# A change to a kernel

A Trainium2 kernel in Tile. Each change is traced through the code before it is run; then its result is given, and at the end why.

## The inputs

From the reference program:

~~~python
D_MODEL = 1024
BATCH = 1
SEQ = 2048
DEPTH = 1
N_MIXERS = 3
EPS = 1e-6
CONV_WIDTH = 3
E_CONV = 2 * D_MODEL
HEAD_DIM = 64
ATT_HEADS = D_MODEL // HEAD_DIM
E_ATT = ATT_HEADS * HEAD_DIM
DILATION_PATTERNS = ((128, 1), (512, 4), (2048, 16))
N_DIL_GROUPS = len(DILATION_PATTERNS)
ATT_BLOCK = 128
REL_BUCKETS = 32
REL_MAX_DIST = 2048
NEG_INF = -1e30
E_SSM = D_MODEL
SSM_GROUP = 16
SSM_GROUPS = E_SSM // SSM_GROUP
SSM_STATE = 64
DT_MIN = 0.001
DT_MAX = 0.1
kernel_name = 'hybrid_conv_dilattn_s5_adaln_trunk'
_drawn_inputs = setup_inputs
def setup_inputs(seed: int = 0) -> dict:
    key = jax.random.key(seed)
    ks = iter(jax.random.split(key, 64))
    def nrm(shape, scale):
        return jax.random.normal(next(ks), shape, jnp.float32) * scale
    D = D_MODEL
    inp = {}
    inp['x'] = nrm((BATCH, SEQ, D), 1.0)
    inp['c'] = nrm((BATCH, D), 1.0)
    inp['rel_bias'] = nrm((REL_BUCKETS, N_DIL_GROUPS * ATT_HEADS), 0.1)
    inp['final_g'] = 1.0 + nrm((D,), 0.01)
    def ada(prefix):
        inp[prefix + 'ada_w'] = nrm((D, 3 * D), 0.5 * D ** -0.5)
        inp[prefix + 'ada_b'] = nrm((3 * D,), 0.01)
    def conv_layer(prefix):
        ada(prefix)
        inp[prefix + 'w_in'] = nrm((D, 4 * E_CONV), D ** -0.5)
        inp[prefix + 'conv_w'] = nrm((CONV_WIDTH, E_CONV), CONV_WIDTH ** -0.5)
        inp[prefix + 'conv_b'] = nrm((E_CONV,), 0.01)
        inp[prefix + 'w_out'] = nrm((E_CONV, D), E_CONV ** -0.5)
    conv_layer('l0_')
    ada('l1_')
    inp['l1_w_in'] = nrm((D, (3 * N_DIL_GROUPS + 1) * E_ATT), D ** -0.5)
    inp['l1_w_out'] = nrm((E_ATT, D), E_ATT ** -0.5)
    ada('l2_')
    inp['l2_w_in'] = nrm((D, 2 * E_SSM), D ** -0.5)
    inp['l2_log_dt'] = jax.random.uniform(next(ks), (SSM_GROUPS,), jnp.float32, math.log(DT_MIN), math.log(DT_MAX))
    inp['l2_lambda_re'] = -0.5 + nrm((SSM_GROUPS, SSM_STATE), 0.01)
    inp['l2_lambda_im'] = math.pi * jnp.arange(SSM_STATE, dtype=jnp.float32)[None, :] + nrm((SSM_GROUPS, SSM_STATE), 0.01)
    inp['l2_b_re'] = nrm((SSM_GROUPS, SSM_STATE, SSM_GROUP), (2 * SSM_GROUP) ** -0.5)
    inp['l2_b_im'] = nrm((SSM_GROUPS, SSM_STATE, SSM_GROUP), (2 * SSM_GROUP) ** -0.5)
    inp['l2_c_re'] = nrm((SSM_GROUPS, SSM_GROUP, SSM_STATE), SSM_STATE ** -0.5)
    inp['l2_c_im'] = nrm((SSM_GROUPS, SSM_GROUP, SSM_STATE), SSM_STATE ** -0.5)
    inp['l2_d_skip'] = nrm((E_SSM,), 1.0)
    inp['l2_w_glu'] = nrm((E_SSM, E_SSM), E_SSM ** -0.5)
    inp['l2_b_glu'] = nrm((E_SSM,), 0.01)
    inp['l2_w_out'] = nrm((E_SSM, D), E_SSM ** -0.5)
    conv_layer('l3_')
    return inp
def setup_inputs(seed=0):
    import zlib
    import numpy as np
    out = dict(_drawn_inputs(seed))
    spreads = {}
    factors = {'final_g': 35.599, 'l0_ada_b': 5.339, 'l0_conv_b': 26.422}
    for name, (base, spread) in spreads.items():
        noise = np.random.default_rng([zlib.crc32(name.encode()), seed]).standard_normal(out[name].shape)
        drawn = base * np.exp(spread * noise) if base else spread * noise
        out[name] = jnp.asarray(drawn.astype(out[name].dtype))
    for name, factor in factors.items():
        out[name] = (out[name] * factor).astype(out[name].dtype)
    return out
~~~

## The kernel

This version passes the check below. Lines that stand in the diff are not repeated here, as marked.

~~~python
from contextlib import ExitStack
import concourse.bass as bass
import concourse.tile as tile
from concourse import mybir
from concourse.masks import make_identity
from concourse._compat import with_exitstack
F32 = mybir.dt.float32
F32R = mybir.dt.float32r
AF = mybir.ActivationFunctionType
ALU = mybir.AluOpType
P = 128
EPS = 1e-6
@with_exitstack
def trunk_kernel(ctx: ExitStack, tc: tile.TileContext, x, c, final_g, ada_w, ada_b,
                 w_in, conv_w, conv_b, w_out, out):
    nc = tc.nc
    S, D = x.shape
# ... lines 18 to 50 stand in the diff
    nc.scalar.activation(sc, c_sb, AF.Silu)
    ident = const.tile([P, P], F32, name="ident")
    make_identity(nc, ident)
    ones = const.tile([P, P], F32, name="ones")
    nc.vector.memset(ones, 1.0)
    ones_r = const.tile([P, P], F32R, name="ones_r")
    nc.vector.tensor_copy(ones_r, ones)
    nhalf = const.tile([P, 1], F32, name="nhalf")
    nc.vector.memset(nhalf, -0.5)
    tails = const.tile([P, NJ, CW - 1], F32, name="tails")
    nc.vector.memset(tails, 0.0)
    scale1 = const.tile([P, KD], F32, name="scale1")
# ... lines 63 to 74 stand in the diff
        nc.gpsimd.tensor_scalar(ms, ss[:, 0:1], ss[:, 1:2], EPS, ALU.add, ALU.add)
        rs = small.tile([P, 1], F32, name="rs", tag="rs")
        nc.gpsimd.tensor_tensor(rs, ms, nhalf, ALU.pow)
# ... lines 78 to 193 stand in the diff
            nc.tensor.transpose(ps[:, j * (CW + 1):(j + 1) * (CW + 1)], rs[j // KD][:CW + 1, i * P:(i + 1) * P],
# ... lines 195 to 474 stand in the diff
    nc = _bacc.Bacc("TRN2", target_bir_lowering=False, num_devices=1)
    args = [nc.dram_tensor(f"in_{n}_dram", shapes[n], F32, kind="ExternalInput").ap() for n in _INS]
    args[0] = args[0].rearrange("b s d -> (b s) d")
    o = nc.dram_tensor("out_0_dram", shapes['x'], F32, kind="ExternalOutput").ap()
    with tile.TileContext(nc) as tc:
        trunk_kernel(tc, *args, o.rearrange("b s d -> (b s) d"))
    return nc
def kernel(**inputs):
    import numpy as _np
    from concourse.bass_utils import run_bass_kernel_spmd as _run
    arrays = {n: _np.ascontiguousarray(inputs[n]) for n in _INS}
    nc = build({n: a.shape for n, a in arrays.items()})
    r = _run(nc, [{f"in_{n}_dram": a for n, a in arrays.items()}], core_ids=[0])
    return r.results[0]["out_0_dram"]
~~~

## The check

Each version is built for the chip and then run in the instruction-level simulator with its race detector on. The run must end, and the outputs must be finite and agree with the reference within bounds. A version can fail by a data race, a semaphore race, a deadlock, NaN or inf, wrong values, a read of memory that it has not written, or a refusal by the build. The simulator fills memory that was never written with NaN and refuses most reads of bytes that still belong to an earlier tile. Tile gives a tile its slot at its first write; tiles of one tag take their slots in the order in which the code first writes them, while other ready work may be reordered; a deadlock over slots is found when the kernel is built.

## Change 1, to the kernel above

~~~diff
--- before.py
+++ after.py
@@ -18,33 +18,31 @@
     E = w_out.shape[0]
     CW = conv_w.shape[0]
     KD = D // P
+    KH = KD // 2
     NJ = E // P
     CH = 512
     NH = 2
     SH = S // NH
-    NC = SH // CH
-    NT = SH // P
     ST = CH // P
+    NG = 2 * NJ
     U, GC, GB, Z = range(4)
-    QS = (Z, U, GC, GB)
     const = ctx.enter_context(tc.tile_pool(name="const", bufs=1))
-    hpool = ctx.enter_context(tc.tile_pool(name="hpool", bufs=NC * KD))
-    accp = ctx.enter_context(tc.tile_pool(name="accp", bufs=NT))
-    wpool = ctx.enter_context(tc.tile_pool(name="wpool", bufs=5))
+    opp = ctx.enter_context(tc.tile_pool(name="opp", bufs=32))
+    wp = ctx.enter_context(tc.tile_pool(name="wp", bufs=6))
     rawp = ctx.enter_context(tc.tile_pool(name="rawp", bufs=4))
-    wop = ctx.enter_context(tc.tile_pool(name="wop", bufs=2))
-    yp = ctx.enter_context(tc.tile_pool(name="yp", bufs=2))
-    elp = ctx.enter_context(tc.tile_pool(name="elp", bufs=8))
+    sp = ctx.enter_context(tc.tile_pool(name="sp", bufs=4))
+    elp = ctx.enter_context(tc.tile_pool(name="elp", bufs=11))
     small = ctx.enter_context(tc.tile_pool(name="small", bufs=4))
     psum = ctx.enter_context(tc.tile_pool(name="psum", bufs=8, space=bass.MemoryType.PSUM))
+    dram = ctx.enter_context(tc.tile_pool(name="dram", bufs=1, space=bass.MemoryType.DRAM))
     def bank():
         return psum.tile([P, 512], F32, name="ps", tag="ps")
     def raw(name="raw"):
         return rawp.tile([P, D], F32, name=name, tag="raw")
     def el(name):
         return elp.tile([P, CH + CW - 1], F32, name=name, tag="el")
-    def acc_slot(name):
-        return accp.tile([P, D], F32, name=name, tag="acc")
+    def op(name, dt=F32R):
+        return opp.tile([P, 2, CH], dt, name=name, tag="op")
     c_sb = const.tile([P, KD], F32, name="c_sb")
     nc.sync.dma_start(c_sb, c.rearrange("b (p r) -> (b p) r", p=P))
     sc = const.tile([P, KD], F32, name="sc")
@@ -63,12 +61,14 @@
     shift = const.tile([P, KD], F32, name="shift")
     gate = const.tile([P, D], F32, name="gate")
     cpar = const.tile([P, NJ, CW + 1], F32, name="cpar")
+    y_d = dram.tile([NJ, P, S], F32, name="y_d")
+    h_d = dram.tile([2, KD, P, CH], F32, name="h_d")
+    op_d = dram.tile([7, KH, P, 2, CH], F32, name="op_d")
     def warm_up(ps, a, n):
         for _ in range(n):
             nc.tensor.matmul(ps[:, :a.shape[1]], lhsT=a[:, :P], rhs=a, start=True, stop=True)
     def square_sum(ss, src, h):
-        cols = slice(h * 512, (h + 1) * 512)
-        nc.scalar.activation(el("sq")[:, :512], src[:, cols], AF.Square, scale=float(D) ** -0.5,
+        nc.scalar.activation(el("sq")[:, :512], src, AF.Square, scale=float(D) ** -0.5,
                              accum_out=ss[:, h:h + 1])
     def rstd(ss):
         ms = small.tile([P, 1], F32, name="ms", tag="ms")
@@ -78,116 +78,85 @@
         return rs
     def sums():
         return small.tile([P, 2], F32, name="ss", tag="ss")
-    def token_rows(hf, t):
-        return slice(hf * SH + t * P, hf * SH + (t + 1) * P)
-    def load_x(hf, ci, slot):
+    def load_x(ci):
         xs = []
         for t in range(ci * ST, (ci + 1) * ST):
-            a = slot("xn")
-            nc.sync.dma_start(a, x[token_rows(hf, t), :])
+            a = op("xn", F32)
+            nc.sync.dma_start(a.rearrange("p h n -> p (h n)"), x[t * P:(t + 1) * P, :])
             xs.append(a)
         return xs
-    def norm_x(xs, on_vector):
-        for i, a in enumerate(xs):
-            ss = sums()
-            for h in range(2):
-                square_sum(ss, a, h)
-            rs = rstd(ss)
-            if i < on_vector:
-                nc.vector.tensor_scalar_mul(a, a, rs)
-            else:
-                nc.scalar.activation(a, a, AF.Copy, scale=rs)
-    def turn_x(xns, k, ts=range(ST), tp=None):
-        tp = bank() if tp is None else tp
-        for t in ts:
-            nc.tensor.transpose(tp[:, t * P:(t + 1) * P], xns[t][:, k * P:(k + 1) * P], ident)
+    def norm_x(a):
+        ss = sums()
+        for h in range(2):
+            square_sum(ss, a[:, h], h)
+        nc.vector.tensor_scalar_mul(a, a, rstd(ss))
+    def turn_x(xns, k):
+        tp = bank()
+        for t, a in enumerate(xns):
+            nc.tensor.transpose(tp[:, t * P:(t + 1) * P], a[:, k // KH, k % KH * P:(k % KH + 1) * P], ident)
         return tp
-    def make_h(tp, k, on_scalar=False, sub=nc.gpsimd.tensor_sub):
-        h = el("h")[:, :CH]
-        hh = hpool.tile([P, CH], F32R, name="hh", tag="hh")
-        hl = hpool.tile([P, CH], F32R, name="hl", tag="hl")
-        for a in (hh, h) if on_scalar else (h,):
-            nc.scalar.activation(a, tp, AF.Identity, bias=shift[:, k:k + 1], scale=scale1[:, k:k + 1])
-        if not on_scalar:
-            nc.vector.tensor_copy(hh, h)
-        sub(hl, h, hh.bitcast(F32))
-        return hh, hl
-    def make_hs(xns, ks, subs=(nc.gpsimd.tensor_sub,)):
-        return [make_h(turn_x(xns, k), k, sub=subs[k % len(subs)]) for k in ks]
+    def make_h(a, tp, k):
+        nc.scalar.activation(a, tp, AF.Identity, bias=shift[:, k:k + 1], scale=scale1[:, k:k + 1])
+    def split(src, hi, lo, eng):
+        nc.scalar.copy(hi, src)
+        eng.tensor_sub(lo, src, hi.bitcast(F32))
+    def split_op(src, eng=nc.vector):
+        t = op("b")
+        split(src, t[:, 0], t[:, 1], eng)
+        return t
     ada_v = ada_w.rearrange("(p r) (t n) -> p r t n", p=P, t=3)
-    ada_n = [0]
-    def ada_slot():
-        ada_n[0] += 1
-        return yp.tile([P, 1024], F32, name="ada", tag=("yh", "yl")[ada_n[0] % 2])
-    MK = KD // 2
-    def mod_start(cols, t0, nt, tag):
-        m = wop.tile([P, nt, cols.stop - cols.start], F32, name="mod", tag=tag)
+    MC = 2 * P
+    AR = 2
+    def mod_start(k):
+        m = sp.tile([P, 2, MC], F32, name="mod", tag="sp")
         nc.vector.memset(m, 0.0)
-        nc.sync.dma_start(m[0:1], ada_b.rearrange("(o t n) -> o t n", o=1, t=3)[:, t0:t0 + nt, cols])
+        nc.sync.dma_start(m[0:1], ada_b.rearrange("(o t n) -> o t n", o=1, t=3)[:, 0:2, k * P:k * P + MC])
         return m
-    R = 1024 // (2 * P)
     def load_ada(k):
         tiles = []
-        for r0 in range(0, KD, R):
-            a = ada_slot().rearrange("p (r t n) -> p r t n", r=R, t=2)
+        for r in range(0, KD, AR):
+            a = op("ada", F32).rearrange("p r (t n) -> p r t n", t=2)
             for t in range(2):
-                nc.sync.dma_start(a[:, :, t, :], ada_v[:, r0:r0 + R, t, k * P:(k + 1) * P])
+                nc.sync.dma_start(a[:, :, t, :], ada_v[:, r:r + AR, t, k * P:k * P + MC])
             tiles.append(a)
-        return [tiles[r // R][:, r % R] for r in range(KD)]
-    def mod_cols(mods, k):
-        return mods[k // MK][:, :, k % MK * P:(k % MK + 1) * P]
-    def mod_sum(m, ada):
-        for r, a in enumerate(ada):
-            nc.vector.scalar_tensor_tensor(m, a, sc[:, r:r + 1], m, ALU.mult, ALU.add)
+        return tiles
+    def mod_sum(m, tiles):
+        for i, a in enumerate(tiles):
+            for r in range(AR):
+                nc.vector.scalar_tensor_tensor(m, a[:, r], sc[:, i * AR + r:i * AR + r + 1], m, ALU.mult, ALU.add)
     def mod_turn(m, k):
         ps = bank()
         for t in range(2):
-            nc.tensor.matmul(ps[:, t:t + 1], lhsT=m[:, t], rhs=ones[:, 0:1], start=True, stop=True)
-        mod_done(ps, k)
-    def mod_done(ps, k):
+            nc.tensor.matmul(ps[:, t:t + 1], lhsT=m[:, t, k % 2 * P:(k % 2 + 1) * P], rhs=ones[:, 0:1],
+                             start=True, stop=True)
         nc.scalar.copy(shift[:, k:k + 1], ps[:, 0:1])
         nc.scalar.add(scale1[:, k:k + 1], ps[:, 1:2], 1.0)
-    def mod_product(m, ada, rows):
-        ps = bank()
-        row = ps[0:1, 0:2 * P].rearrange("p (t n) -> p t n", t=2)
-        todo = [(sc[:, r:r + 1], ada[r]) for r in rows] + [(ones[:, 0:1], m)]
-        for n, (a, b) in enumerate(todo):
-            nc.tensor.matmul(row, lhsT=a, rhs=b, start=n == 0, stop=n == len(todo) - 1)
-        return row
-    def mod_product_turn(row, k):
-        sb = el("row")[0:1, 0:2 * P]
-        nc.scalar.copy(sb.rearrange("p (t n) -> p t n", t=2), row)
-        ps = bank()
-        for t in range(2):
-            nc.tensor.transpose(ps[:, t:t + 1], sb[:, t * P:(t + 1) * P], ident[0:1, 0:1])
-        mod_done(ps, k)
-    def gate_sum(m, rows):
-        for r in rows:
-            a = raw()
+    def make_gate():
+        m = op("gate_m", F32).rearrange("p h n -> p (h n)")
+        nc.vector.memset(m, 0.0)
+        nc.sync.dma_start(m[0:1], ada_b.rearrange("(o t n) -> o t n", o=1, t=3)[:, 2, :])
+        for r in range(KD):
+            a = op("ada_g", F32).rearrange("p h n -> p (h n)")
             nc.sync.dma_start(a, ada_v[:, r, 2, :])
             nc.vector.scalar_tensor_tensor(m, a, sc[:, r:r + 1], m, ALU.mult, ALU.add)
-    def gate_parts(m):
-        hi = wop.tile([P, D], F32R, name="m_hi", tag="wo_hi")
-        lo = wop.tile([P, D], F32R, name="m_lo", tag="wo_lo")
-        nc.scalar.copy(hi, m)
-        nc.gpsimd.tensor_sub(lo, m, hi.bitcast(F32))
-        return hi, lo
-    def spread_gate(parts):
+            yield
+        parts = [op("m_part").rearrange("p h n -> p (h n)") for _ in range(2)]
+        split(m, *parts, nc.vector)
+        yield
         for h in range(2):
             ps = bank()
             for n, a in enumerate(parts):
                 nc.tensor.matmul(ps, lhsT=ones_r, rhs=a[:, h * 512:(h + 1) * 512], start=n == 0, stop=n == 1)
             nc.scalar.copy(gate[:, h * 512:(h + 1) * 512], ps)
-    def load_conv():
+            yield
+    def make_conv():
         rs = []
         for h in range(E // D):
-            r = acc_slot("conv")
+            r = raw("conv")
             cols = slice(h * D, (h + 1) * D)
             nc.sync.dma_start(r[0:CW, :], conv_w[:, cols])
             nc.sync.dma_start(r[CW:CW + 1, :], conv_b[cols].unsqueeze(0))
             rs.append(r)
-        return rs
-    def turn_conv(rs):
         ps = bank()
         for j in range(NJ):
             i = j % KD
@@ -195,280 +164,365 @@
                                 ident[:CW + 1, :CW + 1])
         nc.vector.tensor_copy(cpar.rearrange("p j w -> p (j w)"), ps[:, :NJ * (CW + 1)])
     w_view = w_in.rearrange("(k p) (q j n) -> p k q j n", p=P, q=4, j=NJ)
-    def split(src, hi, lo, eng):
-        nc.scalar.copy(hi, src)
-        eng.tensor_sub(lo, src, hi.bitcast(F32))
-    class KWeights:
-        def __init__(self, j, qs, pool, tags):
-            self.j, self.qs = j, qs
-            self.n = len(qs) * P
-            self.raw = raw()[:, :2 * self.n]
-            self.parts = [pool.tile([P, 2 * self.n], F32R, name="w", tag=tag) for tag in tags]
-        def cols(self, k):
-            return slice(k % 2 * self.n, (k % 2 + 1) * self.n)
-        def load(self, k):
-            qs = self.qs
-            nc.sync.dma_start(self.raw[:, self.cols(k)].rearrange("p (q n) -> p q n", q=len(qs)),
-                              w_view[:, k, qs.start:qs.stop:qs.step, self.j, :])
-        def split(self, k, eng):
-            cols = self.cols(k)
-            split(self.raw[:, cols], *[t[:, cols] for t in self.parts], eng)
-        def at(self, k, q):
-            i = k % 2 * len(self.qs) + self.qs.index(q)
-            return [t[:, i * P:(i + 1) * P] for t in self.parts]
-    w_todo = []
-    w_ready = {}
-    def w_ahead(n=1):
-        for _ in range(min(n, len(w_todo))):
-            j, q = w_todo.pop(0)
-            r = raw()
-            nc.sync.dma_start(r.rearrange("p (k n) -> p k n", k=KD), w_view[:, :, q, j, :])
-            w_ready[j, q] = [wpool.tile([P, KD * P], F32R, name=tag, tag=tag) for tag in ("w_hi", "w_lo")]
-            split(r, *w_ready[j, q], nc.vector)
-    def w_by_q(j, q):
-        while (j, q) not in w_ready:
-            w_ahead()
-        parts = w_ready[j, q]
-        def at(k):
-            return [t[:, k * P:(k + 1) * P] for t in parts]
-        return at
-    def load_wo(j):
-        r = raw()
-        nc.sync.dma_start(r, w_out[j * P:(j + 1) * P, :])
-        nc.vector.tensor_mul(r, r, gate)
-        hi = wop.tile([P, D], F32R, name="wo_hi", tag="wo_hi")
-        lo = wop.tile([P, D], F32R, name="wo_lo", tag="wo_lo")
-        nc.scalar.copy(hi, r)
-        nc.gpsimd.tensor_sub(lo, r, hi.bitcast(F32))
-        return hi, lo
-    def mm_in(banks, w, hs, k):
-        hi, lo = w
-        for a, i in ((lo, 0), (hi, 0), (hi, 1)):
-            for ps, h in zip(banks, hs):
-                nc.tensor.matmul(ps, lhsT=a, rhs=h[k][i], start=(k == 0 and a is lo),
-                                 stop=(k == KD - 1 and i == 1))
+    OPERAND = {1: "A11", 2: "A12", 3: "S4", 4: "A22", 5: "S1", 6: "S2", 7: "S3"}
+    def rows(g):
+        return [(q, g // 2) for q in ((GC, GB) if g % 2 else (Z, U))]
+    class Weights:
+        def __init__(self, g, n=2):
+            self.a = []
+            for q, j in rows(g)[:n]:
+                r = raw()
+                nc.sync.dma_start(r.rearrange("p (k n) -> p k n", k=KD), w_view[:, :, q, j, :])
+                self.a.append([r[:, h * CH:(h + 1) * CH] for h in range(2)])
+            self.s = {}
+        def sum(self, name):
+            if name[0] == "A":
+                return self.a[int(name[1]) - 1][int(name[2]) - 1]
+            if name in self.s:
+                return self.s[name]
+            (a11, a12), (a21, a22) = self.a
+            if name == "S1":
+                d = sp.tile([P, CH], F32, name="s1", tag="sp")
+                nc.gpsimd.tensor_add(d, a21, a22)
+            elif name == "S2":
+                s1 = self.sum("S1")
+                d = sp.tile([P, CH], F32, name="s2", tag="sp")
+                nc.gpsimd.tensor_sub(d, s1, a11)
+            elif name == "S3":
+                d = a21
+                nc.gpsimd.tensor_sub(d, a11, a21)
+            else:
+                d = self.sum("S2")
+                nc.gpsimd.tensor_sub(d, a12, d)
+            self.s[name] = d
+            return d
+        def operand(self, p):
+            t = wp.tile([P, 2, CH], F32R, name="w", tag="w")
+            split(self.sum(OPERAND[p]), t[:, 0], t[:, 1], nc.vector)
+            return t
     PASSES = ((1, 0), (0, 0), (0, 1))
-    def mm_in_k(banks, ws, h, k, passes=PASSES):
-        for part, i in passes:
-            for ps, w in zip(banks, ws):
-                nc.tensor.matmul(ps, lhsT=w[part], rhs=h[k][i], start=(k == 0 and part == 1),
-                                 stop=(k == KD - 1 and i == 1))
+    def product(ps, w, b, first, last):
+        for k in range(KH):
+            for n, (i, m) in enumerate(PASSES):
+                nc.tensor.matmul(ps, lhsT=w[:, i, k * P:(k + 1) * P], rhs=b[k][:, m],
+                                 start=first and k == 0 and n == 0, stop=k == KH - 1 and n == 2,
+                                 skip_group_check=True)
     class Mixer:
-        def __init__(self, j):
-            self.j = j
-            self.sz, self.v, self.t = {}, {}, {}
-            self.yh = None
-        def take(self, q, ci, ps):
+        def __init__(self, hf, j):
+            self.hf, self.j = hf, j
+            self.sz, self.v, self.gc, self.gb = {}, {}, {}, {}
+        def finish(self):
             j = self.j
-            if q == Z:
-                self.sz[ci] = el("sz")[:, :CH]
-                nc.scalar.activation(self.sz[ci], ps, AF.Silu)
-            elif q == U:
-                self.v[ci] = el("v")
-                nc.scalar.copy(self.v[ci][:, 2:], ps)
-            elif q == GC:
+            for ci in range(2):
                 v = self.v[ci]
-                nc.vector.tensor_mul(v[:, 2:], ps, v[:, 2:])
-                nc.gpsimd.tensor_copy(v[:, 0:2], tails[:, j, :])
-                nc.gpsimd.tensor_copy(tails[:, j, :], v[:, CH:CH + 2])
+                left = tails[:, j, :] if ci == 0 else self.v[0][:, CH:CH + 2]
+                nc.gpsimd.tensor_copy(v[:, 0:2], left)
                 t = el("t")[:, :CH]
                 nc.scalar.activation(t, v[:, 2:], AF.Identity, bias=cpar[:, j, 3:4], scale=cpar[:, j, 2:3])
                 for w in (1, 0):
                     nc.vector.scalar_tensor_tensor(t, v[:, w:CH + w], cpar[:, j, w:w + 1], t, ALU.mult, ALU.add)
                 nc.gpsimd.tensor_mul(t, t, self.sz[ci])
-                self.t[ci] = t
+                nc.vector.tensor_mul(t, t, self.gb[ci])
+                r0 = self.hf * SH + ci * CH
+                nc.sync.dma_start(y_d[j, :, r0:r0 + CH], t)
+                yield
+            nc.gpsimd.tensor_copy(tails[:, j, :], self.v[1][:, CH:CH + 2])
+    mixers = {}
+    def mixer(hf, g):
+        if (hf, g // 2) not in mixers:
+            mixers[hf, g // 2] = Mixer(hf, g // 2)
+        return mixers[hf, g // 2]
+    class Pair:
+        def __init__(self, hf, g):
+            self.g, self.mx = g, mixer(hf, g)
+            self.ps = {}
+        def target(self, p):
+            name = {1: "A", 2: "A", 6: "B", 7: "D", 4: "D", 5: "C", 3: "C"}[p]
+            first = name not in self.ps
+            if first:
+                self.ps[name] = bank()
+            return self.ps[name], first
+        def run(self, p, w, bops):
+            ps, first = self.target(p)
+            product(ps, w, bops[p], first, True)
+            self.take(p, ps)
+        def keep_p1(self, a, eng=None):
+            self.u = a
+            (eng or nc.scalar.copy)(a, self.ps["A"])
+        def take_c11(self, a=None):
+            mx, ps = self.mx, self.ps["A"]
+            if self.g % 2 == 0:
+                mx.sz[0] = el("sz")[:, :CH] if a is None else a
+                nc.scalar.activation(mx.sz[0], ps, AF.Silu)
+            elif a is not None:
+                mx.gc[0] = a
+                nc.scalar.copy(a, ps)
             else:
-                t = self.t[ci]
-                cols = slice(ci * CH, (ci + 1) * CH)
-                if self.yh is None:
-                    self.yh = yp.tile([P, SH], F32R, name="yh", tag="yh")
-                    self.yl = yp.tile([P, SH], F32R, name="yl", tag="yl")
-                nc.vector.tensor_mul(t, ps, t)
-                nc.scalar.copy(self.yh[:, cols], t)
-                nc.gpsimd.tensor_sub(self.yl[:, cols], t, self.yh[:, cols].bitcast(F32))
-    def mm_out(parts, t, h, acc):
-        ps = bank()
-        cols = slice(h * 512, (h + 1) * 512)
-        rows = slice(t * P, (t + 1) * P)
-        todo = [(a, b) for mx, (hi, lo) in parts for a, b in ((mx.yl, hi), (mx.yh, hi), (mx.yh, lo))]
-        for n, (a, b) in enumerate(todo):
-            nc.tensor.matmul(ps, lhsT=a[:, rows], rhs=b[:, cols], start=n == 0, stop=n == len(todo) - 1)
-        nc.vector.tensor_add(acc[t][:, cols], acc[t][:, cols], ps)
-    def group(j, q, cis, hs):
-        w = w_by_q(j, q)
-        w_ahead()
-        banks = [bank() for _ in cis]
-        for k in range(KD):
-            mm_in(banks, w(k), [hs[ci] for ci in cis], k)
-        return list(zip(cis, banks))
-    def load_acc(hf):
-        return [a for ci in range(NC) for a in load_x(hf, ci, acc_slot)]
-    def finish(hf, t, acc, rs, fg):
+                nc.vector.tensor_mul(mx.v[0][:, 2:], ps, mx.v[0][:, 2:])
+        def take(self, p, ps):
+            mx, b = self.mx, self.g % 2
+            if p == 1:
+                self.keep_p1(el("u")[:, :CH])
+            elif p == 6:
+                nc.vector.tensor_add(self.u, ps, self.u)
+            elif p == 7:
+                t = el("gb" if b else "v")
+                if b:
+                    self.c22 = mx.gb[1] = t[:, :CH]
+                else:
+                    mx.v[1] = t
+                    self.c22 = t[:, 2:]
+                nc.vector.tensor_add(self.c22, ps, self.u)
+            elif p == 5:
+                nc.vector.tensor_add(self.c22, ps, self.c22)
+            elif p == 2:
+                self.take_c11()
+            elif p == 4:
+                t = el("gb" if b else "v")
+                if b:
+                    c21 = mx.gb[0] = t[:, :CH]
+                else:
+                    mx.v[0] = t
+                    c21 = t[:, 2:]
+                nc.vector.tensor_add(c21, ps, self.u)
+            else:
+                nc.vector.tensor_add(self.u, ps, self.u)
+                if b == 0:
+                    mx.sz[1] = self.u
+                    nc.scalar.activation(self.u, self.u, AF.Silu)
+                else:
+                    if 0 in mx.gc:
+                        nc.vector.tensor_mul(mx.v[0][:, 2:], mx.gc[0], mx.v[0][:, 2:])
+                    nc.vector.tensor_mul(mx.v[1][:, 2:], self.u, mx.v[1][:, 2:])
+    ORDER = (1, 6, 7, 5, 2, 4, 3)
+    EU = 3
+    early = [Pair(0, g) for g in list(range(0, 2 * EU, 2)) + list(range(1, 2 * EU, 2))]
+    for pr in early:
+        pr.target(1)
+    warm_up(early[-1].ps["A"], ones, 28)
+    x0 = load_x(0)
+    mods = [mod_start(k) for k in range(0, KD, 2)]
+    def load_early(k):
+        r = raw()[:, :2 * EU * P]
+        for i, q in enumerate((Z, GC)):
+            nc.sync.dma_start(r[:, i * EU * P:(i + 1) * EU * P].rearrange("p (j n) -> p j n", j=EU),
+                              w_view[:, k, q, 0:EU, :])
+        return r
+    def split_early(r):
+        hi, lo = [wp.tile([P, 2 * EU * P], F32R, name="we", tag="w") for _ in range(2)]
+        split(r, hi, lo, nc.gpsimd)
+        return hi, lo
+    ada = load_ada(0)
+    we = {k: load_early(k) for k in range(2)}
+    for a in x0:
+        norm_x(a)
+    h0 = {}
+    bops = {1: [], 2: []}
+    def half_block(n):
+        ts = [op("hr", F32) for _ in range(2)]
+        return [ts[k // 2][:, k % 2] for k in range(KH)]
+    b11, b21 = half_block("b11"), half_block("b21")
+    for k in range(KD):
+        if k % 2 == 0:
+            mod_sum(mods[k // 2], ada)
+            if k + 2 < KD:
+                ada = load_ada(k + 2)
+                for i in (k + 2, k + 3):
+                    we[i] = load_early(i)
+        mod_turn(mods[k // 2], k)
+        tp = turn_x(x0, k)
+        h = (b11 + b21)[k]
+        make_h(h, tp, k)
+        t = op("b")
+        make_h(t[:, 0], tp, k)
+        nc.vector.tensor_sub(t[:, 1], h, t[:, 0].bitcast(F32))
+        bops[1 if k < KH else 2].append(t)
+        w = split_early(we.pop(k))
+        for n, (i, m) in enumerate(PASSES):
+            for e, pr in enumerate(early):
+                nc.tensor.matmul(pr.ps["A"], lhsT=w[i][:, e * P:(e + 1) * P], rhs=t[:, m],
+                                 start=k == 0 and n == 0, stop=k % KH == KH - 1 and n == 2, skip_group_check=True)
+        if k == KH - 1:
+            keep = [op("keep", F32) for _ in range(2)]
+            for e, pr in enumerate(early):
+                a = keep[e // 2][:, e % 2] if e < 4 else el("u")[:, :CH]
+                pr.keep_p1(a, nc.scalar.copy if e % 2 else nc.vector.tensor_copy)
+    x1 = load_x(1)
+    keep = op("keep", F32)
+    for e, pr in enumerate(early):
+        pr.take_c11(None if e < EU else keep[:, e - EU] if e < EU + 2 else el("gc")[:, :CH])
+    for a in x1:
+        norm_x(a)
+    b12, b22 = half_block("b12"), half_block("b22")
+    for k in range(KD):
+        make_h((b12 + b22)[k], turn_x(x1, k), k)
+    make_conv()
+    both = (nc.vector, nc.gpsimd)
+    def sums_of(k, b11, b12, b21, b22, t2):
+        nc.vector.tensor_sub(b11, b12, b11)
+        nc.vector.tensor_sub(t2, b22, b11)
+    t2 = [sp.tile([P, CH], F32, name="t2", tag="sp") for _ in range(KH)]
+    for k in range(KH):
+        nc.vector.tensor_sub(b11[k], b12[k], b11[k])
+        nc.vector.tensor_sub(t2[k], b22[k], b11[k])
+    bops[6] = [split_op(t2[k], both[k % 2]) for k in range(KH)]
+    for k in range(KH):
+        both[k % 2].tensor_sub(b12[k], b22[k], b12[k])
+    bops[7] = [split_op(b12[k], both[k % 2]) for k in range(KH)]
+    bops[5] = [split_op(b11[k], both[k % 2]) for k in range(KH)]
+    for k in range(KH):
+        both[k % 2].tensor_sub(b21[k], b21[k], t2[k])
+    bops[4] = [split_op(b21[k], both[k % 2]) for k in range(KH)]
+    bops[3] = [split_op(b22[k], both[k % 2]) for k in range(KH)]
+    def make_second():
+        for ci in range(2):
+            xs = load_x(2 + ci)
+            yield
+            for a in xs:
+                norm_x(a)
+                yield
+            for k in range(KD):
+                a = el("h2")[:, :CH]
+                make_h(a, turn_x(xs, k), k)
+                nc.sync.dma_start(h_d[ci, k], a)
+                yield
+        for k in range(KH):
+            (b11, b21), (b12, b22) = ab = [op("hr", F32).rearrange("p h n -> h p n") for _ in range(2)]
+            for ci in range(2):
+                for i in range(2):
+                    nc.sync.dma_start(ab[ci][i], h_d[ci, k + i * KH])
+            yield
+            def put(p, src):
+                t = split_op(src)
+                nc.sync.dma_start(op_d[p - 1, k], t.bitcast(F32))
+            put(1, b11)
+            yield
+            put(2, b21)
+            yield
+            put(3, b22)
+            yield
+            t2 = el("t2")[:, :CH]
+            nc.vector.tensor_sub(b11, b12, b11)
+            put(5, b11)
+            yield
+            nc.vector.tensor_sub(t2, b22, b11)
+            put(6, t2)
+            yield
+            nc.vector.tensor_sub(b12, b22, b12)
+            put(7, b12)
+            yield
+            nc.vector.tensor_sub(b21, b21, t2)
+            put(4, b21)
+            yield
+    work = [(0, g, p) for g in range(2 * EU) for p in ORDER if p not in (1, 2)]
+    work += [(0, g, p) for g in range(2 * EU, NG) for p in ORDER]
+    work += [(1, g, p) for g in range(NG) for p in ORDER]
+    pairs = {(0, pr.g): pr for pr in early}
+    weights, ready = {}, {}
+    AHEAD = 4
+    def prepare(n):
+        if n >= len(work):
+            return
+        hf, g, p = work[n]
+        for d in (0, 1):
+            i = (hf * NG + g + d)
+            if i < 2 * NG and i not in weights:
+                weights[i] = Weights(i % NG)
+        ready[n] = weights[hf * NG + g].operand(p)
+    def side():
+        yield from make_gate()
+        yield from make_second()
+    jobs = [side()]
+    for n in range(AHEAD):
+        prepare(n)
+    second = {}
+    for n, (hf, g, p) in enumerate(work):
+        prepare(n + AHEAD)
+        if (hf, g) not in pairs:
+            pairs[hf, g] = Pair(hf, g)
+        pr = pairs[hf, g]
+        pr.run(p, ready.pop(n), second if hf else bops)
+        if hf == 0 and g == NG - 1:
+            i = ORDER.index(p)
+            for q in ORDER[i:i + 1]:
+                second[q] = []
+                for k in range(KH):
+                    t = op("b")
+                    nc.sync.dma_start(t.bitcast(F32), op_d[q - 1, k])
+                    second[q].append(t)
+        if p == ORDER[-1]:
+            del pairs[hf, g]
+            weights.pop(hf * NG + g, None)
+            if g % 2:
+                jobs.insert(0, pr.mx.finish())
+                del mixers[hf, g // 2]
+        if n % 2 == 0 or len(jobs) > 1:
+            while jobs:
+                if next(jobs[0], StopIteration) is StopIteration:
+                    jobs.pop(0)
+                    continue
+                break
+    for j in jobs:
+        for _ in j:
+            pass
+    wo = []
+    def load_wo(j):
+        r = raw()
+        nc.sync.dma_start(r, w_out[j * P:(j + 1) * P, :])
+        parts = [op("wo").rearrange("p h n -> p (h n)") for _ in range(2)]
+        split(r, *parts, nc.vector)
+        wo.append(parts)
+    fg = [sp.tile([P, 512], F32, name="fg", tag="sp") for _ in range(2)]
+    for h in range(2):
+        nc.sync.dma_start(fg[h], final_g[h * 512:(h + 1) * 512].partition_broadcast(P))
+    JQ = 4
+    def load_y(t):
+        parts = []
+        for j0 in range(0, NJ, 2 * JQ):
+            r = raw("yr").rearrange("p (j n) -> p j n", n=P)
+            nc.sync.dma_start(r, y_d[j0:j0 + 2 * JQ, :, t * P:(t + 1) * P].rearrange("j p n -> p j n"))
+            for i in range(2):
+                hi = wp.tile([P, JQ, P], F32R, name="yh", tag="w")
+                lo = elp.tile([P, JQ, P], F32R, name="yl", tag="el")
+                split(r[:, i * JQ:(i + 1) * JQ], hi, lo, nc.vector)
+                parts.append((hi, lo))
+        return parts
+    def mm_out(ps, parts, j, h):
+        hi, lo = [a[:, j % JQ, :] for a in parts[j // JQ]]
+        wh, wl = [a[:, h * 512:(h + 1) * 512] for a in wo[j]]
+        for n, (a, b) in enumerate(((lo, wh), (hi, wh), (hi, wl))):
+            nc.tensor.matmul(ps, lhsT=a, rhs=b, start=j == 0 and n == 0, stop=j == NJ - 1 and n == 2)
+    def finish(t, banks):
+        xa = raw("xa")
+        nc.sync.dma_start(xa, x[t * P:(t + 1) * P, :])
+        ss = sums()
         for h in range(2):
             cols = slice(h * 512, (h + 1) * 512)
-            a, g = acc[t][:, cols], fg[h][:, :512]
-            if h == 0 or t == NT - 1:
-                nc.vector.scalar_tensor_tensor(a, a, rs, g, ALU.mult, ALU.mult)
-            else:
-                nc.scalar.activation(a, a, AF.Copy, scale=rs)
-                nc.gpsimd.tensor_mul(a, a, g)
-            nc.sync.dma_start(out[token_rows(hf, t), cols], a)
-    def last_products(hf, acc, parts, between):
-        fg = []
+            a = el("a")[:, :512]
+            nc.vector.tensor_mul(a, banks[h], gate[:, cols])
+            nc.gpsimd.tensor_add(xa[:, cols], xa[:, cols], a)
+            square_sum(ss, xa[:, cols], h)
+        rs = rstd(ss)
         for h in range(2):
-            a = el("fg")
-            nc.sync.dma_start(a[:, :512], final_g[h * 512:(h + 1) * 512].partition_broadcast(P))
-            fg.append(a)
-        todo = []
-        for t in range(NT):
-            ss = sums()
-            for h in range(2):
-                mm_out(parts, t, h, acc)
-                square_sum(ss, acc[t], h)
-            todo.append((t, acc, rstd(ss)))
-            if t > 1:
-                finish(hf, *todo.pop(0), fg)
-            between(t)
-        for a in todo:
-            finish(hf, *a, fg)
-    early = [(0, q) for q in QS] + [(1, Z), (1, U)]
-    first = [bank() for _ in early]
-    warm_up(first[-1], ones, 28)
-    x0 = load_x(0, 0, acc_slot)
-    mods = [mod_start(slice(b * MK * P, (b + 1) * MK * P), 0, 2, "wo_hi") for b in range(KD // MK)]
-    gate_m = mod_start(slice(0, D), 2, 1, "wo_lo")[:, 0]
-    norm_x(x0, 3)
-    w_first = ([], [])
-    def load_first(k):
-        if k % 2 == 0:
-            w_first[0].append(KWeights(0, range(4), wpool, ("w_hi", "w_lo")))
-            w_first[1].append(KWeights(1, range(U, Z + 1, Z - U), hpool, ("hh", "hl")))
-        for w in w_first:
-            w[-1].load(k)
-    def split_first(k, eng):
-        for w in w_first:
-            w[k // 2].split(k, eng)
-    def first_products(k, passes=PASSES):
-        mm_in_k(first, [w_first[j][k // 2].at(k, q) for j, q in early], h0, k, passes)
-    h0 = []
-    ada = load_ada(0)
-    load_first(0)
-    tp = bank()
-    for t in range(ST - 1):
-        turn_x(x0, 0, (t,), tp)
-        warm_up(first[-1], ones, 1)
-    mod_sum(mod_cols(mods, 0), ada[:R])
-    row = mod_product(mod_cols(mods, 0), ada, range(R, KD))
-    turn_x(x0, 0, (ST - 1,), tp)
-    split_first(0, nc.vector)
-    ada = load_ada(1)
-    for k in range(KD):
-        ahead = 2 if 0 < k < 3 else 0
-        if k == 0:
-            mod_product_turn(row, k)
-            warm_up(first[-1], w_first[0][0].parts[1][:, :CH], 8)
-        else:
-            tp = turn_x(x0, k)
-            first_products(k - 1, PASSES[:ahead])
-            mod_turn(mod_cols(mods, k), k)
-        if k + 1 < KD:
-            mod_sum(mod_cols(mods, k + 1), ada)
-            if k + 2 < KD:
-                ada = load_ada(k + 2)
-            load_first(k + 1)
-        else:
-            w_todo += [(1, q) for q in (GC, Z, U, GB)] + [(j, q) for j in range(2, NJ) for q in QS]
-            w_ahead()
-            x1 = load_x(0, 1, acc_slot)
-        h0.append(make_h(tp, k, on_scalar=True))
-        if k + 1 < KD:
-            split_first(k + 1, nc.gpsimd)
-        if k == 2:
-            conv = load_conv()
-        if k == 5:
-            turn_conv(conv)
-        if k == KD - 1:
-            norm_x(x1, ST)
-        if k > 0:
-            first_products(k - 1, PASSES[ahead:])
-    first_products(KD - 1)
-    mixers = [Mixer(0), Mixer(1)]
-    first = dict(zip(early, first))
-    for j, q in ((0, Z), (0, U), (1, Z), (1, U)):
-        mixers[j].take(q, 0, first[j, q])
-    h1 = make_hs(x1, range(2))
-    (_, third), = group(1, GC, (0,), [h0])
-    h1 += make_hs(x1, range(2, 3))
-    for q in (GC, GB):
-        mixers[0].take(q, 0, first[0, q])
-    mixers[1].take(GC, 0, third)
-    w_ahead()
-    second = [bank() for q in QS]
-    for k in range(KD):
-        if k >= len(h1):
-            h1 += make_hs(x1, (k,))
-        mm_in_k(second, [w_first[0][k // 2].at(k, q) for q in QS], h1, k)
-    for q, ps in zip(QS, second):
-        mixers[0].take(q, 1, ps)
-    acc = load_acc(0)
-    hs = [h0, h1]
-    both = tuple(range(NC))
-    by_q = [(q, both) for q in QS]
-    by_chunk = [(q, (ci,)) for ci in range(NC) for q in QS]
-    for hf in range(NH):
-        more = hf + 1 < NH
-        prev = None
-        for j in range(1 if hf == 0 else 0, NJ):
-            begin = hf == 0 and j == 1
-            last = j == NJ - 1
-            mx = mixers[1] if begin else Mixer(j)
-            units = [] if j == 0 or last else [(t, h) for t in range(NT) for h in range(2)]
-            groups = by_q
-            if begin:
-                groups = [(q, (1,)) for q in (Z, U, GC)] + [(GB, both)]
-            elif j == 0 or last:
-                groups = by_chunk
-            for g, (q, cis) in enumerate(groups):
-                for ci, ps in group(j, q, cis, hs):
-                    mx.take(q, ci, ps)
-                if begin and g < 2:
-                    gate_sum(gate_m, range(g * KD // 2, (g + 1) * KD // 2))
-                if begin and g == 2:
-                    spread_gate(gate_parts(gate_m))
-                    prev = (mixers[0], load_wo(0))
-                if g == (0 if last else len(groups) - 2):
-                    wo = load_wo(j)
-                if not begin or g > 2:
-                    n = -(-len(units) // (len(groups) - g))
-                    for u in units[:n]:
-                        mm_out([prev], *u, acc)
-                    units = units[n:]
-                if last and more and g == 2:
-                    xs = load_x(hf + 1, 0, raw)
-                    norm_x(xs, 2)
-                    nh = []
-                if last and more and g > len(QS):
-                    nh += make_hs(xs, range(len(nh), min(KD, len(nh) + 3)))
-                if hf > 0 and j == 0 and g in (1, 2):
-                    hs[1] += make_hs(xs, range(len(hs[1]), len(hs[1]) + KD // 2),
-                                     (nc.gpsimd.tensor_sub, nc.vector.tensor_sub))
-            if last:
-                if more:
-                    w_todo += [(j, q) for j in range(NJ) for q in QS]
-                    w_ahead()
-                def between(t):
-                    nonlocal xs
-                    if more and t < 3:
-                        w_ahead()
-                    elif more and t == 4:
-                        xs = load_x(hf + 1, 1, raw)
-                    elif more and t == 6:
-                        norm_x(xs, 2)
-                last_products(hf, acc, [prev, (mx, wo)], between)
-                if more:
-                    acc = load_acc(hf + 1)
-                    hs = [nh, []]
-            prev = (mx, wo)
+            a = xa[:, h * 512:(h + 1) * 512]
+            nc.vector.scalar_tensor_tensor(a, a, rs, fg[h], ALU.mult, ALU.mult)
+            nc.sync.dma_start(out[t * P:(t + 1) * P, h * 512:(h + 1) * 512], a)
+    NT = S // P
+    blocks = [[0, 1]] + [[t] for t in range(2, NT)]
+    ys = {t: load_y(t) for t in blocks[0]}
+    for b, ts in enumerate(blocks):
+        banks = {t: [bank() for _ in range(2)] for t in ts}
+        for j in range(NJ):
+            if j >= len(wo):
+                load_wo(j)
+            for t in ts:
+                for h in range(2):
+                    mm_out(banks[t][h], ys[t], j, h)
+            if j == NJ // 2 and b + 1 < len(blocks):
+                for t in blocks[b + 1]:
+                    ys[t] = load_y(t)
+        for t in ts:
+            finish(t, banks[t])
 _INS = ['x', 'c', 'final_g', 'l0_ada_w', 'l0_ada_b', 'l0_w_in', 'l0_conv_w', 'l0_conv_b', 'l0_w_out']
 def build(shapes):
     import concourse.bacc as _bacc
~~~

### Trace

1. Hunks in order.
- Pools: `opp` (32 slots of 4096 B, tag "op"), `wp` (6, "w"), `sp` (4 of 2048 B), `elp` (8 to 11), `dram`. `hpool`, `accp`, `wpool`, `wop`, `yp` go.
- DRAM tiles `y_d`, `h_d`, `op_d`; `square_sum` now takes a 512-wide slice.
- `load_x`, `norm_x`, `turn_x`, `make_h`, `split_op` move to [P,2,512] tiles.
- Modulation, gate and conv loading move to `op`, `sp` and `raw` tiles.
- `Weights`, `Mixer`, `Pair`: seven products per 2x2 block, banks A, B, C, D from the 8 of tag "ps".
- Early phase, `make_second`, the work loop and a separate output phase reading `y_d`.

2. SBUF space. opp 131072, wp 24576, rawp 16384, sp 8192, elp 11 x 2056 rounded to 2080 = 22880, small about 384, const about 6200. The sum is about 209690 B. The Trainium skill's SBUF page gives about 208 KiB usable, 212992 B. About 3.2 KiB remain, so it fits.

3. Is the seven-product algebra right? `OPERAND` gives A11, A12, S4, A22, S1, S2, S3. S1 = a21+a22, S2 = S1-a11, S3 = a11-a21 written over a21, S4 = a12-S2 written over S2. For an ordinary pair, S1 is formed at p=6 before a21 is overwritten at p=7. S2 is split at p=6, before p=3 overwrites it. B side: T1 = b12-b11, T2 = b22-T1, T3 = b22-b12, and `b21[k] - t2[k]` = -T4.

4. Takes: u = P1, then P1+P6. c22 = P7+u, then +P5. Bank A = P1+P2 = C11. Bank D = P7-P4 through the negated operand, plus u = C21. Bank C = P5+P3, plus u = C12. All four match. `first` is true once per bank, so the second product adds on set bits. The PSUM page allows a synchronised read in mid-group.

5. Routing. Even g has rows Z, U: C11 and C12 are sz[0], sz[1]; C21 and C22 are v[0], v[1]. Odd g has GC, GB: v[0] is multiplied by C11, v[1] by u at p=3, and gb takes C21 and C22. In early pairs gc[0] is kept and applied at p=3. `left` for ci=1 is columns 512:514 of v[0], tokens 510 and 511. `tails` is written after ci=1. Values close.

6. Early phase. `early` is g = 0,2,4,1,3,5; `load_early` lays Z j0..2, then GC j0..2, so column block e matches. k<4 makes P1, copied by `keep_p1`; k>=4 adds P2. Six A banks plus `mod_turn` and `turn_x` banks make 8. Raws: two for k=0,1 and two for k=2,3 make 4. sp: four mods, later four t2, then S1 and S2.

7. "op" slots before the work loop. In the early loop: xn 4, hr 4, b 8, keep 2, ada up to 8, making 26. After x1 is consumed: b 8, hr 8, keep 3 = 19. bops[6] gives 23; bops[7] 27, then 25; bops[5] 29, then 27; bops[4] 31, then 29. bops[3]: 30, 31, one b22 tile freed, 31, 32, then 31. It just fits; 28 operands plus 3 keep tiles stay.

8. Can `make_gate` deadlock? `gate_m` takes slot 32, so the first `ada_g` waits for a keep tile. The third keep tile (gc of g=1 and g=3) frees at g=3, p=3, n=19. Gate steps run at n = 0,2,4,6,8,11,12,14; the split is at 16 and the first gate bank at 18.

9. Could that bank block g=3? Its banks are first written at n=15,16,17; p4 and p3 reuse D and C. So n=19 needs no bank behind the gate's, and the gate touches no el, raw, w or sp tile. The first keep frees, and the eight `ada_g` pass through that slot. `m_part` needs a second slot: keep[0] frees in the finish of j=1 at n=20, which uses no bank. No cycle; it relies on later ready work going ahead.

10. `load_x(2)` comes at n=22: 28 operands, keep[1] and four xn make 33. The fourth xn waits for the finish of j=2, ci=1, at n=30. Norms of the first three occur at n=24,26,28; the fourth's `sq` is at n=31, after that finish in code. The "el" order therefore does not trap it.

11. "el" count. Entering the loop: u 2, sz 3, gc 1 = 6. Pair 0 adds v1, v0, gb1, gb0 = 10; `t` makes 11, then sz and gb free. Steady state holds 7, plus `t` and a side tile: at most about 9. When side work is exhausted finish starts at n+1 beside u', still within 11.

12. Is `op_d` written before its reads? Side work in `make_second` has 26+32 = 58 yields, about 7 steps per 14 products from n=22, ending near n=140. Reads start at g=31, n=205. `put` covers p = 1,2,3,5,6,7,4 for all k. Each second operand reuses four slots freed by product p: 28+4 = 32 at most. `h_d` is stored before its loads in code, and all are Tile tiles, so dependencies are tracked.

13. Weights: two raws for g and two for g+1 make 4; g+2 is loaded only when g's operands are prepared. "w": AHEAD 4 plus one in use, within 6.

14. Output phase. `wo` takes 16 x 2 = 32 op slots, exactly the pool; every older op tile is finished and none follows. Block 0 needs 8 `yh` from 6 slots. The seventh waits for j=0..3, which use the first and fifth. The fourth yr raw is held meanwhile, but three raws remain for `load_wo`. At j=8 four freed slots have served 7, 8, 9, 10; j=11 frees the rest. Later blocks hold 2+4. No cycle.

15. Legality. GpSimd operands are all SBUF; each VectorE instruction reads at most one PSUM tensor. `t.bitcast(F32)` sends already rounded bits through DRAM to an F32R tile. Whether a builder check rejects a DMA-produced F32R operand is not stated. Likewise `(b11, b21), (b12, b22) = ab` iterates a view with h leading; each index yields a [P,512] view, and the Trainium skill does not say whether iteration is supported. Neither is a shown fault.

16. Arithmetic: each operand is hi plus lo in three passes, so the extra sums cost little accuracy. The gate is now applied after the product, `banks[h]` times `gate`, which is equivalent per output column.

17. No fault followed to a failure. The riskiest access is `ada_g` on a full pool; it is closed by `nc.vector.tensor_mul(mx.v[0][:, 2:], mx.gc[0], mx.v[0][:, 2:])` at g=3, which frees a keep tile without needing a bank behind the gate's. What doubt is left concerns slot waits and builder checks. The forecast is a pass.

Verdict before the run: it passes the check (chance of passing: 66 in 100).

### Result

The version passed the check. It also gave the right result on a Trainium2 chip.

## Why change 1 passed

A near version deadlocked:

~~~text
DeadlockException: Deadlock detected!
Tile b_817 (needed by I-818, InstTensorCopy from kernel.py::101) is waiting for a slot of tag 'op' of pool 'opp' (bufs=32); all of that tag's slots are held by b_258, b_294, b_356, b_392, b_464, b_500, b_544, b_580, b_752, b_755, b_758, b_761, b_768, b_771, b_774, b_777, b_780, b_783, b_786, b_789, b_796, b_799, b_802, b_805, b_808, b_811, b_814, hr_667, keep_417, keep_418, keep_613, keep_614.
Tile raw_1317 (needed by I-1318, InstDMACopy from kernel.py::175) is waiting for a slot of tag 'raw' (without tag= or offset=, a tile's tag is its name) of pool 'rawp' (bufs=4); all of that tag's slots are held by raw_1090, raw_1092, raw_1196, raw_1198.
[cut]
~~~

From that version to this one:

~~~diff
--- before.py
+++ after.py
@@ -349,7 +349,7 @@
                 pr.keep_p1(a, nc.scalar.copy if e % 2 else nc.vector.tensor_copy)
     x1 = load_x(1)
-    keep = [op("keep", F32) for _ in range(2)]
+    keep = op("keep", F32)
     for e, pr in enumerate(early):
-        pr.take_c11(None if e < EU else keep[(e - EU) // 2][:, (e - EU) % 2])
+        pr.take_c11(None if e < EU else keep[:, e - EU] if e < EU + 2 else el("gc")[:, :CH])
     for a in x1:
         norm_x(a)
~~~

The tight place is the fill of tag 'op' while the operand tiles are built. Before `bops[3]` the live tiles are 24 operand tiles, the two `b22` tiles and three keep tiles, 29 of 32. The first two `bops[3]` tiles make 31, the first `b22` tile then frees, and the last two make 32. The second `b22` tile frees only after the fourth split, because that split reads `b22[3]`.

What keeps it at 32 is `keep = op("keep", F32)` with `keep[:, e - EU] if e < EU + 2 else el("gc")[:, :CH]`: one tile holds the C11 copies of g=1 and g=3, and that of g=5 goes to tag "el".

The near version took two tiles there, so it needed 33. Its message lists 27 b tiles, `hr_667` and four keep tiles, with `b_817` waiting; by the order of writes that is likely the fourth `bops[3]` tile. None of the holders can free: `hr_667` waits for that split, while the keep tiles wait for pairs' p=3 product, which needs `bops[3]`. The raw wait in the message is likely a consequence. The slot rule comes from the message and from the statement under "The check" that slots are given at first write.

The trace in hindsight. Step 7 decided it: its recount reaches 32 at the fourth `bops[3]` tile and leaves 31, which is exactly the margin the near version lacked. 

Step 17 ranked `ada_g` as the riskiest access, while the near run shows the tighter place to be the one in step 7, "It just fits". Steps 8 and 9 on the gate recount correctly.

Step 15 left two doubts to unseen builder behaviour: the DMA-produced F32R operand and the iterated view. The passing build and simulator run settle both for this kernel; the reported chip run gave the right result. The pass also bears out the slot orders that steps 10, 11 and 14 argued.

To carry over. When long-lived tiles share a tag with operands that are built before anything consumes them, count the live tiles at each first write up to the last operand, including the source that this last split still reads. One extra keep tile was enough to deadlock here.
